# A change to a kernel

A Trainium2 kernel in raw Bass. Each change is traced through the code before it is run; then its result is given, and at the end why.

## The inputs

From the reference program:

~~~python
D_MODEL = 1024
BATCH = 1
SEQ = 512
DEPTH = 1
CHUNK = 64
D_MIX = D_MODEL
D_GMLP = D_MIX // 2
GMLP_GROUPS = 4
GMLP_GROUP_DIM = D_GMLP // GMLP_GROUPS
GMLP_BLOCK = 128
D_SB = D_MIX - D_GMLP
SB_HEADS = 8
SB_HEAD_DIM = D_SB // SB_HEADS
SB_QBLOCK = 128
N_EXPERTS = 64
TOP_K = 8
N_GROUPS = 8
TOPK_GROUPS = 4
D_EXPERT = D_MODEL // 4
D_SHARED = D_EXPERT
ROUTED_SCALE = 2.5
EPS = 1e-6
D_IN = 2 * D_GMLP + 3 * D_SB
kernel_name = 'hybrid_gmlp_stickbreak_moe_block'
_drawn_inputs = setup_inputs
def setup_inputs(seed: int = 0) -> dict:
    key = jax.random.key(seed)
    ks = jax.random.split(key, 24)
    n = lambda k, shape, s: jax.random.normal(k, shape, jnp.float32) * s
    L, D, E, F = DEPTH, D_MODEL, N_EXPERTS, D_EXPERT
    return {
        'x': n(ks[0], (BATCH, SEQ, D), 1.0),
        'c': n(ks[1], (BATCH, D), 1.0),
        'w_ada': n(ks[2], (L, D, 6 * D), 0.5 * D ** -0.5),
        'b_ada': n(ks[3], (L, 6 * D), 0.02),
        'g_pre_mix': 1.0 + n(ks[4], (L, D), 0.02),
        'w_in': n(ks[5], (L, D, D_IN), D ** -0.5),
        'ln_sgu_g': 1.0 + n(ks[6], (L, D_GMLP), 0.02),
        'ln_sgu_b': n(ks[7], (L, D_GMLP), 0.02),
        'w_spatial': n(ks[8], (L, GMLP_GROUPS, GMLP_BLOCK, GMLP_BLOCK), GMLP_BLOCK ** -0.5),
        'b_spatial': 1.0 + n(ks[9], (L, GMLP_GROUPS, GMLP_BLOCK), 0.1),
        'g_branch': 1.0 + n(ks[10], (L, D_MIX), 0.02),
        'w_out': n(ks[11], (L, D_MIX, D), D_MIX ** -0.5),
        'g_post_mix': 1.0 + n(ks[12], (L, D), 0.02),
        'g_pre_ffn': 1.0 + n(ks[13], (L, D), 0.02),
        'w_router': n(ks[14], (L, D, E), D ** -0.5),
        'router_bias': n(ks[15], (L, E), 0.01),
        'w_gate': n(ks[16], (L, E, D, F), D ** -0.5),
        'w_up': n(ks[17], (L, E, D, F), D ** -0.5),
        'w_down': n(ks[18], (L, E, F, D), F ** -0.5),
        'ws_gate': n(ks[19], (L, D, D_SHARED), D ** -0.5),
        'ws_up': n(ks[20], (L, D, D_SHARED), D ** -0.5),
        'ws_down': n(ks[21], (L, D_SHARED, D), D_SHARED ** -0.5),
        'g_post_ffn': 1.0 + n(ks[22], (L, D), 0.02),
    }
def setup_inputs(seed=0):
    import zlib
    import numpy as np
    out = dict(_drawn_inputs(seed))
    spreads = {}
    factors = {'g_pre_mix': 3.143,
     'ln_sgu_g': 6.824,
     'ln_sgu_b': 7.047,
     'g_branch': 4.027,
     'g_post_mix': 3.784,
     'g_post_ffn': 8.0}
    for name, (base, spread) in spreads.items():
        noise = np.random.default_rng([zlib.crc32(name.encode()), seed]).standard_normal(out[name].shape)
        drawn = base * np.exp(spread * noise) if base else spread * noise
        out[name] = __import__('jax').numpy.asarray(drawn.astype(out[name].dtype))
    for name, factor in factors.items():
        out[name] = (out[name] * factor).astype(out[name].dtype)
    return out
~~~

## The kernel

This version passes the check below. Parts that the changes do not touch are left out, as marked.

~~~python
from contextlib import ExitStack
import concourse.bass as bass
from concourse import mybir
F32 = mybir.dt.float32
F32R = mybir.dt.float32r
BF16 = mybir.dt.bfloat16
I32 = mybir.dt.int32
ALU = mybir.AluOpType
ACT = mybir.ActivationFunctionType
AX_X = mybir.AxisListType.X
P = 128
D = 1024
T = 512
TT = T // P
# ... lines 15 to 19 left out
HEADS = 8
HD = 64
CHUNK = 64
E = 64
# ... lines 24 to 32 left out
BANK = 512
# ... lines 34 to 39 left out
def block_kernel(nc, x, c, w_ada, b_ada, g_pre_mix, w_in, ln_sgu_g, ln_sgu_b, w_spatial, b_spatial,
                 g_branch, w_out, g_post_mix, g_pre_ffn, w_router, router_bias, w_gate, w_up,
                 w_down, ws_gate, ws_up, ws_down, g_post_ffn, out):
    with ExitStack() as ctx:
        def sem(name):
            return ctx.enter_context(nc.semaphore(name))
# ... lines 46 to 56 left out
        acc = at("acc", [P, 2, D], F32, 16 * KB)
        grow = at("grow", [P, D], F32, 24 * KB)
# ... lines 59 to 73 left out
        h2t = at("h2t", [P, KD, T], F32, 120 * KB)
        vv = at("vv", [P, TT, 512], F32, 128 * KB)
        wsd = at("wsd", [P, KF, D], F32, 40 * KB)
        ga1 = at("ga1", [P, D], F32, 0)
# ... lines 78 to 99 left out
        scores = at("scores", [P, TT, E], F32, 184 * KB)
# ... lines 101 to 128 left out
        ones = small("ones", [P, P], F32)
# ... lines 130 to 179 left out
        ps = ctx.enter_context(nc.psum_tensor("ps", [P, 8 * BANK], F32))
        def bank(b, n=1):
            return ps[:, b * BANK:(b + n) * BANK]
# ... lines 183 to 189 left out
        row_in = sem("row_in")
        grow_in = sem("grow_in")
        ada_in = [sem(f"ada_in{s}") for s in range(ADA_SLOTS)]
        sh_mm = sem("sh_mm")
        sh_ok = sem("sh_ok")
        ada_used = sem("ada_used")
# ... lines 196 to 218 left out
        row_ok = sem("row_ok")
# ... lines 220 to 231 left out
        og_tr = sem("og_tr")
        og_ev = sem("og_ev")
        og_lo = sem("og_lo")
# ... lines 235 to 310 left out
        wg_v = w_gate.rearrange("e (p k) f -> e p (k f)", k=KD)
        wu_v = w_up.rearrange("e (p k) f -> e p (k f)", k=KD)
        wd_v = w_down.rearrange("e (p k) n -> e p (k n)", k=KF)
# ... lines 314 to 322 stand in the diff
        COLG = [2 * DG, 2 * DG + 512, 2 * DG + 1024, DG, 0]
        PIECES = 2 * len(COLG)
        H1_BANK = [0, 1, 2, 3, 4, 5, 6, 4]
# ... lines 326 to 331 stand in the diff
        OV = 2 * BANK
        ZOFF = {3: 0, 2: 512, 0: 896, 1: 1024}
        ZW = {t: P * (t + 1) for t in range(TT)}
# ... lines 335 to 344 left out
        def _(sp):
            sp.dma_start(c_col[:, :], c.rearrange("(p k) -> p k", k=KD)).then_inc(c_in, 16)
            for t in range(TT):
                sp.dma_start(xs[:, t, :], x[t * P:(t + 1) * P, :]).then_inc(x_in[t], 16)
            def load_win(i):
                g, h = i // 2, i % 2
                sp.dma_start(wraw[:, i % 2], win_v[:, KH * h:KH * (h + 1), COLG[g]:COLG[g] + 512])\
                  .then_inc(win_first[i], 16)
            for n in range(4 * len(CHUNKS)):
                g, q = ada_piece(n)
# ... lines 355 to 372 stand in the diff
            for j in range(KH):
                sp.dma_start(woraw[:, 2 * j:2 * j + 2, :], wo_v[:, 2 * j:2 * j + 2, :]).then_inc(wo_in[j], 16)
            def load_gate_up(e, s):
                sp.dma_start(raw[:, s, 0, :], wg_v[bass.ds(e, 1)].rearrange("e p f -> p (e f)")).then_inc(wg_in[s], 16)
                sp.dma_start(raw[:, s, 1, :], wu_v[bass.ds(e, 1)].rearrange("e p f -> p (e f)")).then_inc(wu_in[s], 16)
            def load_down(e, s):
                sp.dma_start(rawd[:, s].rearrange("p k n -> p (k n)"), wd_v[bass.ds(e, 1)].rearrange("e p f -> p (e f)"))\
                  .then_inc(wd_in[s], 16)
            for t in range(TT):
                sp.wait_ge(h2_ok, t + 1)
                sp.dma_start(h_rows[t * P:(t + 1) * P, :], h2p[:, t % 2].rearrange("p k q -> p (k q)"))\
# ... lines 384 to 387 left out
            def split_done(b):
                if isinstance(b, int) and b == 0:
                    sp.wait_ge(lo_pool, 2)
                else:
                    sp.wait_ge(lo_dve, b * 2)
            split_done(0)
            load_gate_up(2, 0)
            sp.wait_ge(sdn_mm, TT)
# ... lines 396 to 398 left out
            def refill(i, s, e, e_down):
                split_done(num(*after(i, s, -2)))
                load_gate_up(e, s)
                sp.wait_ge(dn_mm, num(*after(i, s, -3)))
                load_down(e_down, s)
            with sp.Fori(2, E // 2) as i:
                for s in range(SLOTS):
                    refill(i, s, num(i, s), num(i - 1, s))
            sp.wait_ge(over_ok, 1)
            m = sp.value_load(npair[0:1, 0:1], min_val=0, max_val=OVER // 2)
            with sp.If(m > 0):
                with sp.Fori(E // 2, m + E // 2) as i:
                    for s in range(SLOTS):
                        e = sp.value_load(eid[0:1, bass.ds(num(i, s), 1)], min_val=0, max_val=E - 1)
                        e_down = sp.value_load(eid[0:1, bass.ds(num(i - 1, s), 1)], min_val=0, max_val=E - 1)
                        refill(i, s, e, e_down)
            for s in range(SLOTS):
                e_down = sp.value_load(eid[0:1, bass.ds(m * 2 + (E - 2 + s), 1)], min_val=0, max_val=E - 1)
                sp.wait_ge(dn_mm, m * 2 + (E - 3 + s))
                load_down(e_down, s)
            for s in range(SLOTS):
                sp.wait_ge(scattered[s], m * 16 + 16 * (E // 2))
            for t in range(TT):
                for g in range(2):
                    sp.dma_start(yall[:, t, 4 * g:4 * g + 4], y_v[t][:, 4 * g:4 * g + 4]).then_inc(y_in[2 * t + g], 16)
            for t in range(TT):
                for hf in range(2):
                    cols = slice(hf * 512, (hf + 1) * 512)
                    sp.wait_ge(out_ok, 2 * t + hf + 1)
                    sp.dma_start(out[t * P:(t + 1) * P, cols], xs[:, t, cols]).then_inc(out_done, 16)
            sp.wait_ge(out_done, 16 * 2 * TT)
        @block.gpsimd
        def _(gp):
# ... lines 432 to 440 left out
            gp.memset(ones[:, :], 1.0)
# ... lines 442 to 484 left out
            gp.wait_ge(o_mm, HEADS)
# ... lines 486 to 531 left out
            with gp.If(n > 0):
                with gp.Fori(0, n) as j:
                    e = gp.value_load(eid[0:1, bass.ds(j + E, 1)], min_val=0, max_val=E - 1)
                    gp.tensor_tensor(posb[:, :, bass.ds(j + E, 1)].rearrange("p t b -> p (t b)"),
                                     posb[:, :, bass.ds(e, 1)].rearrange("p t b -> p (t b)"),
                                     offs[:, bass.ds(j, 1)].to_broadcast([P, TT]), ALU.add).then_inc(fill_step, 1)
# ... lines 538 to 555 left out
        def _(ac):
            A = nc.scalar.activation
# ... lines 558 to 562 left out
            def load(dst, src):
                ac.dma_start(dst, src).then_inc(vec_in, 16)
            def load_row(dst, src):
                ac.dma_start(dst, src).then_inc(row_in, 16)
# ... lines 567 to 571 left out
            A(sc_col[:, :], c_col[:, :], ACT.Silu).then_inc(sc_ok, 1)
            roots = [0]
            def take_root(st, c0=0, c1=TT):
                roots[0] += 1
                ac.wait_ge(var_ok, roots[0])
                A(root[:, st, c0:c1], var[:, st, c0:c1], ACT.Sqrt).then_inc(root_ok, 1)
            for t in range(TT):
                ac.wait_ge(x_in[t], 16)
                ins = A(junk[:, :], xs[:, t, :], ACT.Square, accum_out=stat[:, ST_X, t:t + 1])
# ... lines 581 to 583 left out
            for t in range(TT):
                A(z1[:, t].rearrange("p k q -> p q k"), xs[:, t, :].rearrange("p (q k) -> p q k", k=KD),
                  ACT.Copy, scale=rs[:, ST_X, t:t + 1]).then_inc(z_ok, 1)
            def piece_high(i):
# ... lines 588 to 593 left out
                A(wphi[:, i % 2], wraw[:, i % 2], ACT.Copy).then_inc(wphi_ok, 1)
            ac.wait_ge(sh_mm, 4)
            A(sh_row[:, :], bank(5, 2)[0:1, :], ACT.Copy).then_inc(sh_ok, 1)
            piece_high(0)
            ac.wait_ge(ab_ok, 1)
            for k in range(KD):
                ac.wait_ge(h1_tr, k + 1)
                if k >= 2:
                    ac.wait_ge(h1_dve, k - 1)
# ... lines 603 to 608 stand in the diff
                    if g == 0:
                        ins = A(qt[:, m, :], src, ACT.Copy, scale=HD ** -0.5)
                    elif g == 1:
                        ins = A(kt[:, m, :], src, ACT.Copy)
                    elif g == 2:
                        ins = A(vv[:, m, :], src, ACT.Copy)
                    else:
                        ins = A(v_sb[:, m, :], src, ACT.Gelu_apprx_tanh, accum_out=stat[:, ST_VS, m:m + 1])
                    ins.then_inc(proj_ev, 1)
            def u_out(n):
                ac.wait_ge(u_mm, n + 1)
                A(u_sb[:, n, :], bank(6 + n % 2), ACT.Gelu_apprx_tanh).then_inc(u_ev, 1)
            def og_out(n):
                if n == 0:
                    ac.wait_ge(rs_g_ok, 1)
                ac.wait_ge(g_mm, n + 1)
                t, hf = n // 2, n % 2
                A(og[:, t, hf * 512:(hf + 1) * 512], bank(6 + n % 2), ACT.Copy, scale=rs[:, ST_G, t:t + 1])\
# ... lines 627 to 632 stand in the diff
                if h >= 1:
                    ac.wait_ge(att_ok, h)
                A(rest[:, :], ps[:, 0:1280], ACT.Sigmoid, scale=-1.0).then_inc(beta_ok, 1)
            def weights_out(h):
# ... lines 637 to 639 left out
                A(at_sb[:, :], ps[:, AT0:AT0 + 1280], ACT.Copy).then_inc(a_ok, 1)
            def pair_out(ct):
                ac.wait_ge(o_mm, 2 * ct + 2)
                if ct >= 2:
                    ac.wait_ge(o_lo, ct)
                A(sq[:, :] if ct else sqacc[:, :], bank(5), ACT.Square)
                A(mixhi[1][:, ct, :], bank(5), ACT.Copy, scale=gb[:, 4 + ct:5 + ct]).then_inc(o_ev, 1)
            def wo_high(j):
                ac.wait_ge(wo_in[j], 16)
                A(wohi[:, 2 * j:2 * j + 2, :], woraw[:, 2 * j:2 * j + 2, :], ACT.Copy).then_inc(wohi_ok, 1)
            def gated_out(k):
                ac.wait_ge(og_tr, k + 1)
                A(mixhi[0][:, k, :], bank(6 + k % 2), ACT.Copy, scale=gb[:, k:k + 1]).then_inc(og_ev, 1)
# ... lines 653 to 655 left out
            ac.wait_ge(ada_used, 4)
            load_row(lng[:, :], ln_sgu_g.partition_broadcast(P))
            load_row(lnb[:, :], ln_sgu_b.partition_broadcast(P))
            load_row(ga1[:, :], b_ada[GA1 * D:(GA1 + 1) * D].partition_broadcast(P))
            load_row(a2[:, :], b_ada[SC2 * D:(SC2 + 1) * D].partition_broadcast(P))
            load_row(b2[:, :], b_ada[SH2 * D:(SH2 + 1) * D].partition_broadcast(P))
            load_row(ga2[:, :], b_ada[GA2 * D:(GA2 + 1) * D].partition_broadcast(P))
            load_row(rb[:, :], router_bias.partition_broadcast(P))
            ac.dma_start(grow[:, :], g_post_mix.partition_broadcast(P)).then_inc(grow_in, 16)
            piece_high(3)
# ... lines 666 to 674 stand in the diff
            sigmoids(0)
            ac.wait_ge(vmean_ok, 1)
            for t in range(TT):
                ins = A(junk_v[:, :], v_sb[:, t, :], ACT.Square, accum_out=stat[:, ST_V, t:t + 1])
# ... lines 679 to 683 left out
            u_out(2)
            weights_out(0)
            u_out(3)
            sigmoids(2)
# ... lines 688 to 693 stand in the diff
            weights_out(2)
            gated_out(2)
            gated_out(3)
            ac.wait_ge(og_ok, GROUPS)
            for t in range(TT):
# ... lines 699 to 717 stand in the diff
                if t >= 1:
                    ac.wait_ge(sact_ok, t)
                A(sg[:, :], bank(SH_BANK[t])[:, 0:F], ACT.Silu).then_inc(ssg_ok, 1)
            def shared_evac(t):
# ... lines 722 to 724 left out
                A(sht[:, t % 2], bank(6)[:, 0:F].rearrange("p (k q) -> p k q", k=KF), ACT.Copy)\
                    .then_inc(sat_ev, 1)
            def shared_rows(t):
                ac.wait_ge(sdn_mm, t + 1)
                A(ysh[t][:, :], bank(4, 2), ACT.Copy).then_inc(sdn_ev, 1)
            def high(i, s, half):
# ... lines 731 to 736 left out
                A(whi[:, s, :, cols], raw[:, s, :, cols], ACT.Copy).then_inc(hi_ok, 1)
            def squares_s(t):
                ac.wait_ge(wo_o, t + 1)
                A(junk_s[:, :], og[:, t, :], ACT.Square, accum_out=stat[:, ST_S, t:t + 1]).then_inc(sumsq, 1)
            def squares_o(t):
                ac.wait_ge(wo_x, t + 1)
                A(junk_o[:, :], xs[:, t, :], ACT.Square, accum_out=stat[:, ST_O, t:t + 1]).then_inc(sumsq, 1)
            def rows_out(t):
                ac.wait_ge(h2_tr, t + 1)
                A(h2t[:, :, t * P:(t + 1) * P], bank(S_BANK[t], 2).rearrange("p (k q) -> p k q", k=KD), ACT.Copy)\
                    .then_inc(h2_ev, 1)
            def silu(i, s):
                ac.wait_ge(gu_mm, num(i, s) + 1)
                A(sg[:, :], bank(GU_BANK[s])[:, 0:F], ACT.Silu).then_inc(silu_ok, 1)
            def ht_high(i, s):
                ac.wait_ge(ht_tr, num(i, s) + 1)
                A(hthi[s][:, :, :], bank(0, 2).rearrange("p (k q) -> p k q", k=KD), ACT.Copy).then_inc(hthi_ok, 1)
            def act_rows(i, s):
                ac.wait_ge(at_tr, num(i, s) + 1)
                A(actt[:, :, :], bank(3)[:, 0:F].rearrange("p (k q) -> p k q", k=KF), ACT.Copy).then_inc(actt_ok, 1)
            def y_out(i, s):
# ... lines 758 to 760 left out
                A(ysb[s][:, :], bank(4, 2), ACT.Copy).then_inc(y_ok, 1)
# ... lines 762 to 776 left out
                if t >= 1:
                    rows_out(t - 1)
            take_root(ST_O, TT - 1, TT)
# ... lines 780 to 786 stand in the diff
            high(0, 0, 0)
            high(0, 0, 1)
            shared_rows(0)
# ... lines 790 to 818 left out
            A(root[:, ST_O, 0:1], ones[:, 0:1], ACT.Sqrt).then_inc(root_set, 1)
            ac.wait_ge(root_set, 1)
            for t in range(TT):
                ac.wait_ge(ysum_ok, t + 1)
                A(junk[:, :], yall[:, t, 3, :], ACT.Square, accum_out=stat[:, ST_S, t:t + 1]).then_inc(sumsq, 1)
                take_root(ST_S, t, t + 1)
        @block.tensor
        def _(pe):
            mm = pe.matmul
# ... lines 828 to 834 left out
            def shift_row(n):
                _, q = ada_piece(n)
                pe.wait_ge(ada_in[ADA_SLOT[n]], 16 * ada_count(n))
                for r in range(2):
                    k = 2 * q + r
                    for hf in range(2):
                        ins = mm(bank(5 + hf)[0:1, :], sc_col[:, k:k + 1], ada[ADA_SLOT[n]][:, r, hf * 512:(hf + 1) * 512],
                                 start=(k == 0), stop=(k == KD - 1))
                ins.then_inc(sh_mm, 1)
            pe.wait_ge(sc_ok, 1)
            for n in range(FIRST // 2):
# ... lines 846 to 851 left out
            for k in range(KD):
                ins = mm(ps[:, 7 * BANK + KD + k:7 * BANK + KD + k + 1], shifts[:, k, :], ones[0:1, 0:1],
# ... lines 854 to 856 left out
            cols = acc[:, 0, :].rearrange("p (q k) -> p k q", k=KD)
            for k in range(KD):
                ins = mm(ps[:, 7 * BANK + k:7 * BANK + k + 1], cols[:, k, :], ones[:, 0:1], start=True, stop=True)
            ins.then_inc(mod_mm, 1)
            for k in range(5, KD - 1):
                h1_transposes(k)
            pe.wait_ge(h1_act, H1_BANK[KD - 1] + 1)
# ... lines 864 to 873 stand in the diff
                g, h = i // 2, i % 2
                pe.wait_ge(wplo_dve, i + 1)
                pe.wait_ge(wplo_pool, i + 1)
                if i < 2:
                    pe.wait_ge(h1_dve, KH * (i + 1))
                for m in range(4):
                    if h == 0 and g >= 1:
                        pe.wait_ge(proj_ev, 4 * (g - 1) + m + 1)
                    for k in range(KH):
                        wh, wl = wphi[:, i % 2, k, :], wplo[:, i % 2, k, :]
                        hh, hl = h1hi[:, KH * h + k, :], h1lo[:, KH * h + k, :]
                        for n, (w, x_) in enumerate(((wh, hh), (wl, hh), (wh, hl))):
                            if g < 2:
                                st, mv = w[:, m * P:(m + 1) * P], x_
                            else:
                                st, mv = x_[:, m * P:(m + 1) * P], w
                            ins = mm(bank(m), st, mv, start=(h == 0 and k == 0 and n == 0),
# ... lines 891 to 899 stand in the diff
                    pe.wait_ge(wplo_pool, i + 1)
                    h = i % 2
                    for k in range(KH):
# ... lines 903 to 905 left out
                        for j, (w, x_) in enumerate(((wh, hh), (wl, hh), (wh, hl))):
                            ins = mm(bank(6 + n % 2), x_, w, start=(h == 0 and k == 0 and j == 0),
                                     stop=(h == 1 and k == KH - 1 and j == 2))
                ins.then_inc(u_mm, 1)
            def mix(g):
# ... lines 911 to 916 left out
                mm(bank(6 + g % 2), wspt[:, g, :], v_sb[:, :, g * P:(g + 1) * P], start=True, stop=True)\
                    .then_inc(mixed_mm, 1)
            def gated_tr(k):
                if k < 2:
                    pe.wait_ge(og_ok, 3 + k)
                else:
                    pe.wait_ge(og_lo, k - 1)
                for t in range(TT):
                    ins = transpose(bank(6 + k % 2)[:, t * P:(t + 1) * P], u_sb[:, t, k * P:(k + 1) * P])
                ins.then_inc(og_tr, 1)
# ... lines 927 to 933 stand in the diff
                for k in range(4):
                    for j, (m_, w) in enumerate(((mixhi, wohi), (mixhi, wolo), (mixlo, wohi))):
                        ins = mm(bank(6 + n % 2), m_[0][:, k, t * P:(t + 1) * P], w[:, k, hf * 512:(hf + 1) * 512],
                                 start=(k == 0 and j == 0), stop=(k == 3 and j == 2))
                ins.then_inc(g_mm, 1)
            project(0)
            project(1)
# ... lines 941 to 943 left out
                ins = transpose(bank(4)[:, g * P:(g + 1) * P], wsp[:, g, :])
            ins.then_inc(wsp_tr, 1)
            project(2)
# ... lines 947 to 958 stand in the diff
                    pe.wait_ge(proj_ev, 16)
                else:
                    pe.wait_ge(beta_ok, 2 * h)
                for t in (3, 2, 0, 1):
                    mm(ps[:, ZOFF[t]:ZOFF[t] + ZW[t]], qt[r0:r0 + HD, ct, t * P:(t + 1) * P],
                       kt[r0:r0 + HD, ct, 0:ZW[t]], start=(t != 0), stop=True, skip_group_check=True)
                for t in (3, 2, 0, 1):
                    o = ZOFF[t] + P * t
                    ins = mm(ps[:, o:o + P], identb[:, :], negmask[:, :], start=False, stop=True,
                             skip_group_check=True)
                ins.then_inc(z_mm, 1)
            def weights_tr(h):
                pe.wait_ge(att_ok, h + 1)
                pe.wait_ge(beta_ok, min(2 * h + 4, 2 * HEADS))
                if h >= 1:
                    pe.wait_ge(a_ok, h)
                for t in range(TT):
                    for j in range(t + 1):
                        o = AT0 + AOFF[j] + P * (t - j)
                        i = ZOFF[t] + P * j
                        ins = transpose(ps[:, o:o + P], beta[:, h % 2, i:i + P])
                ins.then_inc(att_tr, 1)
            def values_mm(h):
# ... lines 982 to 985 left out
                for j in range(TT):
                    ins = mm(bank(5)[r0:r0 + HD, j * P:T], vv[:, j, h * HD:(h + 1) * HD],
# ... lines 988 to 990 left out
            def filler(h, part):
                if h < 2:
                    u_chunk(2 * h + part)
                elif h == 2:
                    mix(2 * part)
                    mix(2 * part + 1)
# ... lines 997 to 1013 stand in the diff
                ins = mm(ps[:, 6 * BANK + t:6 * BANK + t + 1], sqacc[:, t * P:(t + 1) * P], ones[:, 0:1],
                         start=True, stop=True)
            ins.then_inc(ss_mm, 1)
            def out_s(t):
# ... lines 1018 to 1022 left out
                for hf in range(2):
                    for k in range(4):
                        for j, (m_, w) in enumerate(((mixhi, wohi), (mixhi, wolo), (mixlo, wohi))):
                            ins = mm(bank(S_BANK[t] + hf), m_[1][:, k, t * P:(t + 1) * P],
                                     w[:, 4 + k, hf * 512:(hf + 1) * 512],
                                     start=(k == 0 and j == 0), stop=(k == 3 and j == 2))
                ins.then_inc(wo_mm, 1)
            def h2_transposes(t):
                pe.wait_ge(h2_ok, t + 1)
                for k in range(KD):
                    ins = transpose(ps[:, S_BANK[t] * BANK + k * P:S_BANK[t] * BANK + (k + 1) * P],
                                    h2p[:, t % 2, k, :])
                ins.then_inc(h2_tr, 1)
# ... lines 1036 to 1042 stand in the diff
            def shared_up(t):
                if t < 2:
                    pe.wait_ge(h2_ev, t + 1)
                for k in range(KD):
                    ins = mm(bank(SH_BANK[t]), h2t[:, k, t * P:(t + 1) * P], wsgu[:, :, k, :],
                             start=(k == 0), stop=(k == KD - 1))
                ins.then_inc(sgu_mm, 1)
# ... lines 1050 to 1058 left out
            def shared_down(t):
# ... lines 1060 to 1062 left out
                for hf in range(2):
                    for k in range(KF):
                        ins = mm(bank(4 + hf), sht[:, t % 2, k, :], wsd[:, k, hf * 512:(hf + 1) * 512],
                                 start=(k == 0), stop=(k == KF - 1))
                ins.then_inc(sdn_mm, 1)
            def positions():
                pe.wait_ge(sel_ok, 1)
                for t in range(TT):
                    for t2 in range(t + 1):
                        ins = mm(ps[:, 7 * BANK + t * E:7 * BANK + (t + 1) * E], (ustrb if t2 == t else onesb)[:, :],
                                 selb[:, t2, :], start=(t2 == 0), stop=(t2 == t))
                ins.then_inc(cnt_mm, 1)
            def tokens():
                for t in range(TT):
                    ins = mm(ps[0:E, OV:OV + 1], selb[:, t, :], onesb[:, 0:1], start=(t == 0), stop=(t == TT - 1))
                ins.then_inc(count_mm, 1)
            def indices(i, s):
                pe.wait_ge(onehot_ok, num(i, s) + 1)
                for t in range(TT):
                    ins = mm(ps[:, 7 * BANK:7 * BANK + VC], s_onehot[:, t, :], vcur[:, t, :],
                             start=(t == 0), stop=(t == TT - 1))
                ins.then_inc(idx_mm, 1)
            def rows_in(i, s):
# ... lines 1086 to 1088 left out
                for k in range(KD):
                    ins = transpose(ps[:, k * P:(k + 1) * P], hg[s][:, k, :])
                ins.then_inc(ht_tr, 1)
            def gate_up(i, s, k0, k1):
                if k0 == 0:
                    pe.wait_ge(htlo_ok, num(i, s) + 1)
                for k in range(k0, k1):
# ... lines 1096 to 1102 left out
                    mm(out_, hthi[s][:, k, :], hi, start=(k == 0), stop=False)
                    mm(out_, hthi[s][:, k, :], lo, start=False, stop=False)
                    ins = mm(out_, htlo[s][:, k, :], hi, start=False, stop=(k == KD - 1))
                if k1 == KD:
                    ins.then_inc(gu_mm, 1)
            def acts_tr(i, s):
                pe.wait_ge(act_ok, num(i, s) + 1)
                for k in range(KF):
                    ins = transpose(ps[:, 3 * BANK + k * P:3 * BANK + (k + 1) * P], act_s[:, k, :])
                ins.then_inc(at_tr, 1)
            def down(i, s):
# ... lines 1114 to 1117 left out
                for hf in range(2):
                    for k in range(KF):
                        ins = mm(bank(4 + hf), actt[:, k, :], rawd[:, s, k, hf * 512:(hf + 1) * 512],
# ... lines 1121 to 1128 left out
                down(*after(i, s, -1))
            for t in range(TT):
                out_s(t)
            h2_transposes(0)
# ... lines 1133 to 1139 stand in the diff
            router(1)
# ... lines 1141 to 1146 stand in the diff
            shared_down(0)
            shared_tr(1)
            positions()
            tokens()
            shared_down(1)
            indices(0, 0)
            shared_up(3)
# ... lines 1154 to 1161 left out
            mm(ps[0:E, OV + 1:OV + 2], ustrb[0:E, 0:E], extb[:, :], start=True, stop=True)
            mm(ps[0:1, OV + 2:OV + 3], extb[:, :], onesb[0:E, 0:1], start=True, stop=True).then_inc(start_mm, 1)
            rows_in(0, 1)
            pe.wait_ge(selx_ok, 1)
            mm(ps[0:1, OV + 64:OV + 64 + OVER], iote[:, :], selx[:, :], start=True, stop=True)
            mm(ps[:, OV + 128:OV + 128 + OVER], ones[0:E, :], jm[:, :], start=True, stop=True).then_inc(over_mm, 1)
# ... lines 1168 to 1181 left out
            def part_sum(t):
# ... lines 1183 to 1186 left out
                for n, rows in enumerate(terms):
# ... lines 1188 to 1191 left out
                    for hf in range(2):
                        ins = mm(bank(b0 + hf), ident[:, :], rows[:, hf * 512:(hf + 1) * 512],
# ... lines 1194 to 1198 left out
        def _(v):
# ... lines 1200 to 1207 left out
            def factor(st, width, c0=0, c1=TT, src=None, wait=True):
# ... lines 1209 to 1212 left out
                V.tensor_scalar(vv_, stat[:, st, c0:c1] if src is None else src, 1.0 / width, EPS,
                                ALU.mult, ALU.add).then_inc(var_ok, 1)
# ... lines 1215 to 1219 left out
                then(V.tensor_scalar(nt[:, c0:c1], nt[:, c0:c1], -0.5, 1.5, ALU.mult, ALU.add))
                then(V.tensor_tensor(r, r, nt[:, c0:c1], ALU.mult))
            v.wait_ge(sc_ok, 1)
            def weigh_piece(n):
                ch, q = ada_piece(n)
                a = 0 if n < FIRST else ch % 2
                if q == 0 and n >= FIRST:
                    v.wait_ge(mod_mm, ch - 1 if ch > 2 else 2)
                v.wait_ge(ada_in[ADA_SLOT[n]], 16 * ada_count(n))
                for r in range(2):
                    k = 2 * q + r
                    src = ada[ADA_SLOT[n]][:, r, :]
                    if k == 0:
                        ins = V.tensor_scalar(acc[:, a, :], src, sc_col[:, 0:1], None, ALU.mult)
                    else:
                        ins = V.scalar_tensor_tensor(out=acc[:, a, :], in0=src, scalar=sc_col[:, k:k + 1],
                                                     in1=acc[:, a, :], op0=ALU.mult, op1=ALU.add)
                    if r == 0:
                        then(ins)
                    else:
                        ins.then_inc(ada_used, 1)
                        v.wait_ge(ada_used, q + 1 if n < FIRST else n - 3)
# ... lines 1242 to 1247 left out
            def gated_low(k):
                v.wait_ge(og_ev, k + 1)
                low_out(0, k, bank(6 + k % 2)).then_inc(og_lo, 1)
            factor(ST_X, D)
            v.sem_inc(rs_x_ok, 1)
            for n in range(FIRST // 2, FIRST):
# ... lines 1254 to 1257 left out
            m = ps[:, 7 * BANK:7 * BANK + 2 * KD]
            then(V.scalar_tensor_tensor(out=a1c[:, :], in0=m[:, 0:KD], scalar=1.0, in1=bsc[:, :],
                                        op0=ALU.add, op1=ALU.add))
            then(V.tensor_tensor(a1c[:, :], a1c[:, :], gpm[:, :], ALU.mult))
            V.tensor_tensor(b1c[:, :], m[:, KD:2 * KD], bsh[:, :], ALU.add).then_inc(ab_ok, 1)
            v.wait_ge(ab_ok, 1)
            def piece_low(i):
                v.wait_ge(wphi_ok, i + 1)
                V.tensor_tensor(wplo[:, i % 2, 0:KH // 2], wraw[:, i % 2, 0:KH // 2],
                                wphi[:, i % 2, 0:KH // 2].bitcast(F32), ALU.subtract).then_inc(wplo_dve, 1)
            for k in range(KD):
                v.wait_ge(h1_act, k + 1)
                then(V.tensor_copy(h1hi[:, k, :], h1f[:, k % 2]))
                V.tensor_tensor(h1lo[:, k, :], h1f[:, k % 2], h1hi[:, k, :].bitcast(F32), ALU.subtract)\
                    .then_inc(h1_dve, 1)
                if k == KH - 1:
                    piece_low(0)
# ... lines 1275 to 1284 stand in the diff
                    ins = V.tensor_tensor(dst[:, :], dst[:, :], grow[:, :], ALU.mult)
                ins.then_inc(row_ok, 1)
            def gate(g):
                v.wait_ge(mixed_mm, g + 1)
                V.scalar_tensor_tensor(out=u_sb[:, :, g * P:(g + 1) * P],
                                       in0=bank(6 + g % 2).rearrange("p (t q) -> p t q", t=TT),
                                       scalar=bsp[:, g:g + 1], in1=u_sb[:, :, g * P:(g + 1) * P],
                                       op0=ALU.add, op1=ALU.mult).then_inc(og_ok, 1)
            def v_norm():
                factor(ST_V, DG)
                for t in range(TT):
# ... lines 1296 to 1298 left out
                    ins = V.tensor_tensor(v_sb[:, t, :], v_sb[:, t, :], lnb[:, :], ALU.add)
                    ins.then_inc(vn_ok, 1) if t == TT - 1 else then(ins)
            def attend(h):
                v.wait_ge(beta_ok, 2 * h + 2)
                then(V.tensor_tensor_scan(rest[:, ::-1], rest[:, ::-1], restart[:, ::-1], 1.0, ALU.mult, ALU.max))
                V.tensor_tensor(beta[:, h % 2, 0:1279], beta[:, h % 2, 0:1279], rest[:, 1:1280], ALU.mult)\
                    .then_inc(att_ok, 1)
            def pair_low(ct):
                v.wait_ge(o_ev, ct + 1)
                if ct >= 1:
                    then(V.tensor_tensor(sqacc[:, :], sqacc[:, :], sq[:, :], ALU.add))
                low_out(1, ct, bank(5)).then_inc(o_lo, 1)
            def weigh(*pieces):
# ... lines 1312 to 1340 stand in the diff
                ins = V.tensor_scalar(v_sb[:, t, :], v_sb[:, t, :], nt[:, t:t + 1], None, ALU.add)
            ins.then_inc(vmean_ok, 1)
            v.wait_ge(restart_ok, 1)
            attend(0)
            v_norm()
            attend(1)
            v.wait_ge(u_ev, TT)
            gate(0)
            gate(1)
# ... lines 1350 to 1355 stand in the diff
            gated_low(2)
# ... lines 1357 to 1367 stand in the diff
            v.sem_inc(rs_sb_ok, 1)
            def project_out(t):
                v.wait_ge(wo_mm, t + 1)
                v.wait_ge(g_ev, 2 * t + 2)
                o = og[:, t, :]
                V.scalar_tensor_tensor(out=o, in0=bank(S_BANK[t], 2), scalar=rs[:, ST_X, t:t + 1], in1=o,
                                       op0=ALU.mult, op1=ALU.add).then_inc(wo_o, 1)
                v.wait_ge(wo_o, t + 1)
            def residual(t):
                o = otmp[:, t % 2, :]
                then(V.tensor_tensor(o, og[:, t, :], ga1[:, :], ALU.mult))
                factor(ST_S, D, t, t + 1)
                V.scalar_tensor_tensor(out=xs[:, t, :], in0=o, scalar=rs[:, ST_S, t:t + 1], in1=xs[:, t, :],
                                       op0=ALU.mult, op1=ALU.add).then_inc(wo_x, 1)
                v.wait_ge(wo_x, t + 1)
                then(V.tensor_tensor(o, xs[:, t, :], a2[:, :], ALU.mult))
            def second_norm(t):
# ... lines 1385 to 1388 left out
                V.scalar_tensor_tensor(out=h2p[:, t % 2].rearrange("p k q -> p q k"),
# ... lines 1390 to 1392 left out
                                       op0=ALU.mult, op1=ALU.add).then_inc(h2_ok, 1)
# ... lines 1394 to 1408 left out
            then(V.tensor_tensor(biased[:, :, :], scores[:, :, :],
                                 rb[:, :].unsqueeze(1).to_broadcast([P, TT, E]), ALU.add))
# ... lines 1411 to 1414 left out
            then(V.tensor_tensor(gs[:, :, :], top2[:, :, :, 0], top2[:, :, :, 1], ALU.add))
# ... lines 1416 to 1426 left out
            then(V.tensor_tensor(gcmp[:, :, :, :], gcmp[:, :, :, :], gcmp2[:, :, :, :], ALU.add))
            then(V.tensor_reduce(gm[:, :, :], gcmp[:, :, :, :], AX_X, ALU.add))
# ... lines 1429 to 1433 left out
            then(V.tensor_scalar(gm[:, :, :], gm[:, :, :], -NEG, NEG, ALU.mult, ALU.add))
            then(V.tensor_tensor(masked[:, :, :].rearrange("p t (g e) -> p t g e", g=EG),
                                 masked[:, :, :].rearrange("p t (g e) -> p t g e", g=EG), gmb, ALU.add))
# ... lines 1437 to 1444 left out
            then(V.tensor_tensor(gates[:, :, 0:E], scores[:, :, :], sel[:, :, :], ALU.mult))
            then(V.tensor_reduce(wsum[:, :], gates[:, :, 0:E], AX_X, ALU.add))
# ... lines 1447 to 1451 left out
            for t in range(TT):
                ins = V.tensor_tensor_scan(rank[:, t, :], ones[:, 0:E], sel[:, t, :], 0.0, ALU.mult, ALU.add)
# ... lines 1454 to 1462 left out
            then(V.scalar_tensor_tensor(out=posm[:, :, :],
                                        in0=ps[:, 7 * BANK:7 * BANK + TT * E].rearrange("p (t e) -> p t e", t=TT),
                                        scalar=1.0, in1=sel[:, :, :], op0=ALU.add, op1=ALU.mult))
            then(V.tensor_scalar(posb[:, :, 0:E], posm[:, :, :], -1.0, None, ALU.add))
            def over_count():
                v.wait_ge(count_mm, 1)
                cnt = ps[0:E, OV:OV + 1]
                then(V.tensor_scalar(ext[:, 0:1], cnt, 128.5, None, ALU.is_gt))
                for lim in (256.5, 384.5):
                    then(V.scalar_tensor_tensor(out=ext[:, 0:1], in0=cnt, scalar=lim, in1=ext[:, 0:1],
                                                op0=ALU.is_gt, op1=ALU.add))
                V.tensor_copy(extb[:, :], ext[:, 0:1]).then_inc(ext_ok, 1)
            def over_select():
                v.wait_ge(start_mm, 1)
                then(V.tensor_copy(ext[:, 1:2], ps[0:E, OV + 1:OV + 2]))
                then(V.tensor_copy(nover[:, :], ps[0:1, OV + 2:OV + 3]))
                then(V.tensor_scalar(npair[:, :], nover[:, :], 1.0, None, ALU.add))
# ... lines 1480 to 1484 left out
                then(V.scalar_tensor_tensor(out=jm[:, :], in0=tmp32[:, :], scalar=1.0, in1=selx[:, :],
                                            op0=ALU.add, op1=ALU.mult))
                V.tensor_scalar(jm[:, :], jm[:, :], -float(P), None, ALU.mult).then_inc(selx_ok, 1)
            def over_tables():
                v.wait_ge(over_mm, 1)
                V.tensor_copy(offs[:, :], ps[:, OV + 128:OV + 128 + OVER])
                V.tensor_copy(eid[:, E:E + OVER], ps[0:1, OV + 64:OV + 64 + OVER]).then_inc(over_ok, 1)
# ... lines 1492 to 1504 left out
            def tables(i, s):
# ... lines 1506 to 1510 left out
                V.tensor_reduce(both, ps[:, 7 * BANK:7 * BANK + VC].rearrange("p (a c) -> p a c", a=2),
                                AX_X, ALU.add).then_inc(slotv_ok, 1)
                v.wait_ge(slotv_ok, b + 1)
                V.tensor_scalar(col(destr, b), both[:, 0:1], -1.0, float(NO_ROW), ALU.mult, ALU.add)\
# ... lines 1515 to 1578 left out
            def add_rows(t):
# ... lines 1580 to 1582 left out
                for r in Y_DVE:
                    then(V.tensor_tensor(y, y, yall[:, t, r, :], ALU.add))
                v.wait_ge(ypart_mm, t + 1)
                V.tensor_tensor(y, y, bank(Y_BANK[t], 2), ALU.add).then_inc(ysum_ok, 1)
                v.wait_ge(ysum_ok, t + 1)
                then(V.tensor_tensor(yall[:, t, 0, :], y, ga2[:, :], ALU.mult))
            def rows_done(t):
                factor(ST_S, D, t, t + 1)
                for hf in range(2):
                    cols = slice(hf * 512, (hf + 1) * 512)
                    V.scalar_tensor_tensor(out=xs[:, t, cols], in0=yall[:, t, 0, cols], scalar=rs[:, ST_S, t:t + 1],
                                           in1=xs[:, t, cols], op0=ALU.mult, op1=ALU.add).then_inc(out_ok, 1)
# ... lines 1595 to 1597 left out
_INS = ['x', 'c', 'w_ada', 'b_ada', 'g_pre_mix', 'w_in', 'ln_sgu_g', 'ln_sgu_b', 'w_spatial', 'b_spatial',
        'g_branch', 'w_out', 'g_post_mix', 'g_pre_ffn', 'w_router', 'router_bias', 'w_gate', 'w_up',
        'w_down', 'ws_gate', 'ws_up', 'ws_down', 'g_post_ffn']
# ... lines 1601 to 1617 left out
~~~

## The check

Each version is built for the chip and then run in the instruction-level simulator with its race detector on. The run must end, and the outputs must be finite and agree with the reference within bounds. A version can fail by a data race, a semaphore race, a deadlock, NaN or inf, wrong values, a read of memory that it has not written, or a refusal by the build. The simulator fills memory that was never written with NaN and refuses most reads of bytes that still belong to an earlier tile.

## Change 1, to the kernel above

~~~diff
--- before.py
+++ after.py
@@ -314,9 +314,11 @@
         y_v = y_rows.rearrange("(t p r) n -> t p r n", r=TOPK, p=P)
         SC1, SH1, GA1, SC2, SH2, GA2 = 1, 0, 2, 4, 3, 5
         FIRST = 8
-        ADA_SLOT = [0, 1, 2, 3, 4, 5, 0, 1] + [6 + n % 2 for n in range(FIRST, 24)]
+        ADA_SLOT = [0, 1, 2, 3, 4, 5, 0, 1, 2, 3, 4, 5, 1, 6, 7, 2, 1, 6, 7, 2, 1, 6, 7, 1]
         def ada_piece(n):
             return n // 4, n % 4
+        def ada_last(n):
+            return max(i for i in range(n) if ADA_SLOT[i] == ADA_SLOT[n])
         def ada_count(n):
             return ADA_SLOT[:n + 1].count(ADA_SLOT[n])
         CHUNKS = [SH1, SC1, GA1, SC2, SH2, GA2]
@@ -326,6 +328,8 @@
         S_BANK = [0, 2, 4, 6]
         SH_BANK = [1, 3, 1, 3]
         AT0 = 1280
+        MOD_BANK = {2: 6, 3: 6, 4: 6, 5: 3}
+        FILL = {4: ((0,), (1,)), 5: ((2,), (3,)), 6: ((), (4,)), 7: ((), (5,)), 8: ((6,), ())}
         GU_BANK = [6, 2]
         Y_BANK = [0, 2, 6, 0]
         Y_PE, Y_DVE = (0, 1, 2, 4), (5, 6, 7)
@@ -355,18 +359,14 @@
                 if n == FIRST:
                     load_win(0)
                     load_win(1)
-                if n in (6, 7):
-                    sp.wait_ge(sh_mm, n - 5)
-                elif n == FIRST:
+                if ADA_SLOT[n] >= 6 and n < 15:
                     sp.wait_ge(h1_tr, KD)
-                elif n >= FIRST + 2:
-                    sp.wait_ge(ada_used, n - 5)
-                if n == 16:
-                    sp.wait_ge(row_ok, 1)
-                    sp.dma_start(grow[:, :], g_pre_ffn.partition_broadcast(P)).then_inc(grow_in, 16)
-                if n == 21:
-                    sp.wait_ge(row_ok, 2)
-                    sp.dma_start(grow[:, :], g_post_ffn.partition_broadcast(P)).then_inc(grow_in, 16)
+                elif n >= 6:
+                    m = ada_last(n)
+                    if m < FIRST // 2:
+                        sp.wait_ge(sh_mm, m + 1)
+                    else:
+                        sp.wait_ge(ada_used, m - 3)
                 sp.dma_start(ada[ADA_SLOT[n]][:, :, :], ada_v[:, 2 * q:2 * q + 2, CHUNKS[g] * D:(CHUNKS[g] + 1) * D])\
                   .then_inc(ada_in[ADA_SLOT[n]], 16)
             sp.wait_ge(u_mm, TT)
@@ -603,6 +603,7 @@
                 A(h1f[:, k % 2], bank(H1_BANK[k]), ACT.Identity, bias=b1c[:, k:k + 1], scale=a1c[:, k:k + 1])\
                     .then_inc(h1_act, 1)
             def evacuate(g):
+                ac.wait_ge(ada_used, (6, 7, 8, 16)[g])
                 for m in range(4):
                     ac.wait_ge(proj_mm, 8 * g + 4 + m + 1)
                     src = bank(m)
@@ -627,6 +628,8 @@
                     .then_inc(g_ev, 1)
             def sigmoids(h):
                 ac.wait_ge(z_mm, h + 1)
+                if h == 0:
+                    ac.wait_ge(ada_used, 19)
                 if h >= 2:
                     ac.wait_ge(att_tr, h - 1)
                 A(beta[:, h % 2], ps[:, 0:1280], ACT.Sigmoid).then_inc(beta_ok, 1)
@@ -666,9 +669,13 @@
             piece_high(4)
             evacuate(1)
             piece_high(5)
+            ac.wait_ge(row_ok, 1)
+            ac.dma_start(grow[:, :], g_pre_ffn.partition_broadcast(P)).then_inc(grow_in, 16)
             piece_high(6)
             evacuate(2)
             piece_high(7)
+            ac.wait_ge(row_ok, 2)
+            ac.dma_start(grow[:, :], g_post_ffn.partition_broadcast(P)).then_inc(grow_in, 16)
             piece_high(8)
             evacuate(3)
             piece_high(9)
@@ -688,6 +695,7 @@
             weights_out(1)
             wo_high(0)
             wo_high(1)
+            pair_out(0)
             sigmoids(3)
             gated_out(0)
             gated_out(1)
@@ -699,19 +707,21 @@
                 ins = A(junk_v[:, :], u_sb[:, t, :], ACT.Square, accum_out=stat[:, ST_G, t:t + 1])
                 ins.then_inc(sumsq, 1) if t == TT - 1 else then(ins)
             take_root(ST_G)
-            pair_out(0)
             for h in range(4, HEADS):
-                n = 2 * (h - 4)
+                if h % 2 == 1:
+                    pair_out((h - 3) // 2)
                 sigmoids(h)
-                og_out(n)
+                for n in FILL[h][0]:
+                    og_out(n)
                 weights_out(h - 1)
-                og_out(n + 1)
+                for n in FILL[h][1]:
+                    og_out(n)
                 if h < 6:
                     wo_high(h - 2)
-                if h % 2 == 1:
-                    pair_out((h - 3) // 2)
             weights_out(HEADS - 1)
+            og_out(6)
             pair_out(3)
+            og_out(7)
             take_root(ST_X)
             def shared_silu(t):
                 ac.wait_ge(sgu_mm, t + 1)
@@ -780,7 +790,7 @@
             shared_silu(0)
             rows_out(TT - 1)
             ac.wait_ge(lg_mm, 1)
-            A(scores[:, :, :], ps[:, 2 * BANK:2 * BANK + TT * E].rearrange("p (t e) -> p t e", t=TT),
+            A(scores[:, :, :], ps[:, 0:TT * E].rearrange("p (t e) -> p t e", t=TT),
               ACT.Sigmoid).then_inc(sig_ok, 1)
             shared_evac(0)
             shared_silu(1)
@@ -864,10 +874,10 @@
             h1_transposes(KD - 1)
             def modulation_row(ch):
                 pe.wait_ge(acc_ok, ch)
-                if ch > 2:
+                if 2 < ch < 5:
                     pe.wait_ge(row_ok, ch - 2)
                 for hf in range(2):
-                    ins = mm(bank(6 + hf), ones[:, :], acc[:, ch % 2, hf * 512:(hf + 1) * 512],
+                    ins = mm(bank(MOD_BANK[ch] + hf), ones[:, :], acc[:, ch % 2, hf * 512:(hf + 1) * 512],
                              start=True, stop=True)
                 ins.then_inc(mod_mm, 1)
             def project(i):
@@ -891,9 +901,9 @@
                                      stop=(h == 1 and k == KH - 1 and n == 2))
                     ins.then_inc(proj_mm, 1)
             def u_chunk(n):
-                if n < 2:
-                    pe.wait_ge(row_ok, 4)
-                else:
+                if n == 0:
+                    pe.wait_ge(row_ok, 3)
+                elif n >= 2:
                     pe.wait_ge(u_ev, n - 1)
                 for i in (8, 9):
                     pe.wait_ge(wplo_dve, i + 1)
@@ -927,7 +937,7 @@
             def out_g(n):
                 t, hf = n // 2, n % 2
                 if n < 2:
-                    pe.wait_ge(og_lo, 3 + n)
+                    pe.wait_ge(og_lo, 4)
                     pe.wait_ge(wolo_ok, 2)
                 else:
                     pe.wait_ge(g_ev, n - 1)
@@ -947,12 +957,11 @@
             project(3)
             modulation_row(2)
             project(4)
+            project(5)
             modulation_row(3)
-            project(5)
             project(6)
             modulation_row(4)
             project(7)
-            modulation_row(5)
             def scores_mm(h):
                 r0, ct = HD * (h % 2), h // 2
                 if h == 0:
@@ -997,17 +1006,25 @@
                 elif h == 3:
                     gated_tr(2 * part)
                     gated_tr(2 * part + 1)
-                elif h < HEADS:
-                    out_g(2 * (h - 4) + part)
+                else:
+                    for n in FILL[h][part]:
+                        out_g(n)
             for h in range(HEADS + 1):
                 if h < HEADS:
                     scores_mm(h)
-                filler(h, 0)
+                    filler(h, 0)
+                if h == 0:
+                    modulation_row(5)
+                elif h == 1:
+                    pe.wait_ge(row_ok, 4)
                 if h >= 1:
                     weights_tr(h - 1)
+                if h == HEADS:
+                    filler(h, 0)
                 filler(h, 1)
                 if h >= 1:
                     values_mm(h - 1)
+            out_g(2 * TT - 1)
             pe.wait_ge(o_lo, 4)
             pe.wait_ge(g_ev, 2 * TT - 1)
             for t in range(TT):
@@ -1036,7 +1053,7 @@
             def router(t):
                 pe.wait_ge(h2_ev, t + 1)
                 for k in range(KD):
-                    ins = mm(ps[:, 2 * BANK + t * E:2 * BANK + (t + 1) * E], h2t[:, k, t * P:(t + 1) * P],
+                    ins = mm(ps[:, t * E:(t + 1) * E], h2t[:, k, t * P:(t + 1) * P],
                              wr[:, k, :], start=(k == 0), stop=(k == KD - 1))
                 if t == TT - 1:
                     ins.then_inc(lg_mm, 1)
@@ -1133,7 +1150,6 @@
             pe.wait_ge(wsgu_in, 32)
             shared_up(0)
             h2_transposes(1)
-            shared_up(1)
             pe.wait_ge(wr_in, 16)
             router(0)
             h2_transposes(2)
@@ -1141,6 +1157,7 @@
             h2_transposes(3)
             router(2)
             router(3)
+            shared_up(1)
             shared_tr(0)
             shared_up(2)
             pe.wait_ge(wsd_in, 16)
@@ -1275,10 +1292,10 @@
             def mod_row(ch, dst, gain, plus_one):
                 v.wait_ge(mod_mm, ch + 1)
                 if plus_one:
-                    ins = V.scalar_tensor_tensor(out=dst[:, :], in0=bank(6, 2), scalar=1.0, in1=dst[:, :],
+                    ins = V.scalar_tensor_tensor(out=dst[:, :], in0=bank(MOD_BANK[ch], 2), scalar=1.0, in1=dst[:, :],
                                                  op0=ALU.add, op1=ALU.add)
                 else:
-                    ins = V.tensor_tensor(dst[:, :], bank(6, 2), dst[:, :], ALU.add)
+                    ins = V.tensor_tensor(dst[:, :], bank(MOD_BANK[ch], 2), dst[:, :], ALU.add)
                 if gain:
                     then(ins)
                     v.wait_ge(grow_in, 16 * gain)
@@ -1312,29 +1329,30 @@
                 for n in pieces:
                     weigh_piece(n)
             piece_low(1)
+            weigh(8, 9)
             piece_low(2)
-            weigh(8, 9, 10)
+            weigh(10, 11)
             v.wait_ge(wsp_tr, 1)
             then(V.tensor_copy(wspt[:, :, :], bank(4).rearrange("p (g q) -> p g q", g=GROUPS)))
             V.memset(wspt[CHUNK:P, :, 0:CHUNK], 0.0).then_inc(wsp_ok, 1)
             piece_low(3)
-            weigh(11, 12, 13)
+            weigh(12, 13)
+            v.wait_ge(row_in, 16 * 7)
+            mod_row(2, ga1, 1, False)
             piece_low(4)
             weigh(14, 15)
-            v.wait_ge(row_in, 16 * 7)
-            mod_row(2, ga1, 1, False)
             piece_low(5)
             weigh(16, 17)
             mod_row(3, a2, 2, True)
+            piece_low(6)
             weigh(18, 19)
-            piece_low(6)
+            piece_low(7)
             weigh(20, 21)
-            piece_low(7)
-            weigh(22, 23)
             mod_row(4, b2, 0, False)
             piece_low(8)
+            weigh(22, 23)
+            piece_low(9)
             mod_row(5, ga2, 3, False)
-            piece_low(9)
             v.wait_ge(proj_ev, 16)
             then(V.tensor_scalar(nt[:, :], stat[:, ST_VS, :], -1.0 / DG, None, ALU.mult))
             for t in range(TT):
@@ -1350,6 +1368,7 @@
             attend(2)
             gate(2)
             gate(3)
+            pair_low(0)
             gated_low(0)
             gated_low(1)
             attend(3)
@@ -1357,11 +1376,10 @@
             gated_low(3)
             factor(ST_G, DG)
             v.sem_inc(rs_g_ok, 1)
-            pair_low(0)
             for h in range(4, HEADS):
-                attend(h)
                 if h % 2 == 1:
                     pair_low((h - 3) // 2)
+                attend(h)
             pair_low(3)
             v.wait_ge(ss_mm, 1)
             factor(ST_X, DG, src=ps[:, 6 * BANK:6 * BANK + TT], wait=False)
~~~

### Trace

Step 1. The hunks in order.
- `ADA_SLOT`, `ada_last`: pieces 8 to 23 now also use slots 1 to 5.
- `MOD_BANK`, `FILL`: chunk 5's modulation uses banks 3-4; the out_g order becomes a table.
- SP: per-slot waits on `sh_mm`/`ada_used`; the grow reloads leave this queue.
- ACT: `evacuate` and `sigmoids(0)` wait on `ada_used`; grow reloads follow `row_ok`; `pair_out` and `og_out` move; scores are read from ps columns 0-255.
- PE: `modulation_row` placement and waits, `u_chunk`, `out_g`, the head loop, the router bank, `shared_up(1)`.
- DVE: `mod_row` banks, the weigh/piece_low interleave, `pair_low` placement.

Step 2. Slot reloads. `weigh_piece(n)` leaves `ada_used` at n-3; `shift_row(n)` for n = 0..3 leaves `sh_mm` at n+1.
- n=6 (slot 0, last 0) waits sh_mm 1. n=7 waits 2, n=8 (slot 2) 3, n=9 (slot 3) 4.
- n=10 (last 4) waits ada_used 1; n=11 waits 2; n=12 (slot 1, last 7) waits 4.
- n=13 and 14 are the first uses of slots 6 and 7 and wait h1_tr KD.
- n=15 waits 5, n=16 (last 12) waits 9, n=19 (last 15) waits 12, n=22 (last 18) waits 15, n=23 (last 20) waits 17.

Every reload follows the completed read of its slot. Each slot has its own `ada_in`, with one DMA in flight, so the Trainium skill's warning (DMA engines) about two DMAs sharing a semaphore is met.

Step 3. Do later tenants of slots 1-5 overwrite pieces still needed? The addresses are mostly left out. The waits are `(6, 7, 8, 16)[g]`: 6 is piece 9 (last of slot 3), 7 is piece 10 (slot 4), 8 is piece 11 (slot 5), 16 is piece 19 (last of slot 2). That suits qt, kt, vv and v_sb taking slots 3, 4, 5 and 2, each 8 KiB if shaped like vv.
Slot 1 ends with piece 23. The first u_out follows u_mm 1, which needs wplo_dve 10; `piece_low(9)` sits after `weigh(22, 23)` on DVE. `sigmoids(0)` waits 19, which is piece 22, the last of slot 7, and covers slot 6. Other overlays cannot be checked from the printed lines.

Step 4. Does the new interleave deadlock?
- evacuate(0) wants ada_used 6: weigh(8, 9) follows piece_low(1) and needs no evacuation.
- piece_low(2) and weigh(10, 11) give acc_ok 2; piece_low(3) lets project(3) finish; PE then runs modulation_row(2), so mod_row(2) sees mod_mm 3.
- ACT's `row_ok` 1 after piece_high(5) needs only that, and releases the second grow load.
- piece_low(4), weigh(14, 15), piece_low(5): project(5) completes and modulation_row(3) has acc_ok 3 and row_ok 1. mod_row(3) waits grow_in 32, issued before piece_high(6). ACT's `row_ok` 2 follows.
- weigh(20) needs mod_mm 4, already given. mod_row(4) needs project(6) (piece_low(6) done), acc_ok 4 from weigh(18, 19) and row_ok 2.
- evacuate(3) wants 16, also from weigh(18, 19), before piece_low(7).

No cycle appears. Each grow overwrite follows the `row_ok` of the multiply that read grow, and each grow_in count is awaited before the next load.

Step 5. modulation_row(5) writes banks 3-4 after scores_mm(0) and u_chunk(0). Bank 3's last projection was read before proj_ev 16, awaited in scores_mm(0). Bank 4's wspt copy is completed on DVE before the weighs that give acc_ok 5. Scores hold columns 0-1279, so banks 3-4 are clear of them. weights_tr(0) writes from AT0 = 1280, which reaches those banks, but `elif h == 1: pe.wait_ge(row_ok, 4)` comes first. mod_row(5) needs piece_low(9), whose inputs come from ACT before sigmoids(0). u_chunk(0) and (1) use banks 6 and 7, free at row_ok 3. No fault here.

Step 6. pair_out(0) before sigmoids(3). It needs o_mm 2, from values_mm(1) in PE trip h=2, after mix 2 and 3. values_mm(1)'s attention weights come from weights_out(1), earlier on ACT. The mixes need gate(0) and gate(1), which precede attend(2) on DVE; attend(2)'s beta comes from sigmoids(2), already issued. PE's scores_mm(3) is not required. pair_low(0) after gate(3) then has its o_ev. The addresses of sqacc and mixhi[1] are unseen, so their earlier write is the residual uncertainty.

Step 7. Heads 4 to 8.
- h=4: out_g(0) waits og_lo 4, which covers all of mixlo[0]; og_out(0), weights_out(3), og_out(1); values_mm(3) closes the trip.
- h=5: pair_out(1) has o_mm 4; DVE runs pair_low(1) after attend(4), then attend(5), whose beta follows sigmoids(5). That sigmoid needs only attend(4).
- h=6: out_g(4) after weights_tr(5), waiting g_ev 3.
- h=7: pair_out(2) has o_mm 6 and o_lo 2; sigmoids(7) gives the beta_ok 16 that weights_tr(6) wants.
- h=8: weights_tr(7), out_g(6) with g_ev 5, values_mm(7), then out_g(7) with g_ev 6. ACT: weights_out(7), og_out(6), pair_out(3), og_out(7).

Each of out_g 0 to 7 is issued once, and FILL has keys 4 to 8. The chain runs to its end.

Step 8. og_out(7) now follows pair_out(3), so o_lo 4 no longer implies that bank 7 was read. ss_mm writes bank 6, protected by g_ev 7, which is og_out(6). Does out_s(3) overwrite bank 7 too soon? Its waits (lines 1018 to 1022) are left out. It must also respect DVE's ST_X read of bank 6, and `v.sem_inc(rs_sb_ok, 1)` follows a factor whose root is taken on ACT after og_out(7). A wait on that semaphore would cover both banks, but the wait is unseen, so this stays open though not shown as a fault.

Step 9. The router goes to bank 0. h2_transposes(0) used banks 0-1, and router(0) waits h2_ev 1, so rows_out(0) has read them. shared_up(0) holds bank 1. The four start groups in bank 0 run one after another, so no `first_mm` clears an open group (PSUM page). Sigmoid reads after lg_mm. tokens() in bank 2 follows h2_ev 2.
shared_up(1) in bank 3 also follows h2_ev 2; ACT asks for sgu_mm 2 only after scores. shared_up(2) reuses bank 1 after shared_tr(0). rows_in's transposes into bank 0 depend, through the selection, on the scores. This one is sound.

Step 10. No printed line yields a cycle, an unordered access or a stale value. New operands keep their engine and memory kinds. The riskiest access is modulation_row(5) in banks 3-4, closed by the `row_ok` 4 wait before weights_tr(0). Next come the unseen overlays and out_s(3)'s wait on bank 7; if either failed, the outcome would be a data race. The forecast is a pass.

Verdict before the run: it passes the check (chance of passing: 77 in 100).

### Result

The version passed the check. It also gave the right result on a Trainium2 chip.

## Why change 1 passed

A near version failed with a data race:

~~~text
RaceCondition: Single-core race (core 0)
READ(mixghi_74) without proper synchronization with prior op WRITE(mixghi_74) which is Activation instruction #87, but this READ is only synchronized with Activation instructions through #86.
Prior Instruction I-1060 : ACT Activation wait:S[og_tr]>=4 out=[dt.float32r@mixghi_74_set+1536:[[2048, 128], [1, 512]]] in=[dt.float32@ps_set+3584:[[4096, 128], [1, 512]], 0, dt.float32@gb_152_set+3:[[8, 128], [1, 1]], 0] func=ActivationFunctionType.Copy  update:S[og_ev]++1
[cut]
~~~

From that version to this one:

~~~diff
--- before.py
+++ after.py
@@ -791,5 +791,5 @@
             rows_out(TT - 1)
             ac.wait_ge(lg_mm, 1)
-            A(scores[:, :, :], ps[:, 2 * BANK:2 * BANK + TT * E].rearrange("p (t e) -> p t e", t=TT),
+            A(scores[:, :, :], ps[:, 0:TT * E].rearrange("p (t e) -> p t e", t=TT),
               ACT.Sigmoid).then_inc(sig_ok, 1)
             shared_evac(0)
@@ -938,5 +938,5 @@
                 t, hf = n // 2, n % 2
                 if n < 2:
-                    pe.wait_ge(og_lo, 3 + n)
+                    pe.wait_ge(og_lo, 4)
                     pe.wait_ge(wolo_ok, 2)
                 else:
@@ -1054,5 +1054,5 @@
                 pe.wait_ge(h2_ev, t + 1)
                 for k in range(KD):
-                    ins = mm(ps[:, 2 * BANK + t * E:2 * BANK + (t + 1) * E], h2t[:, k, t * P:(t + 1) * P],
+                    ins = mm(ps[:, t * E:(t + 1) * E], h2t[:, k, t * P:(t + 1) * P],
                              wr[:, k, :], start=(k == 0), stop=(k == KD - 1))
                 if t == TT - 1:
~~~

One place where this restructuring can break is `out_g(0)`. Its loop over `k in range(4)` reads all four slices of `mixhi[0]` and `mixlo[0]`. `gated_low(k)` waits `og_ev` k + 1 and then increments `og_lo`, so `pe.wait_ge(og_lo, 4)` puts all four `gated_out` and `gated_low` results before the first matmul. That rule comes from the code.

The near version waited `og_lo` 3 + n, which is 3 for n = 0. It covers `gated_out(2)` but not `gated_out(3)`. The message names that write: offset 1536 is slice 3 of 512, `og_tr` is 4, the `gb` column is 3, and input 3584 is bank 7. The read is synchronized through Activation #86, and the write is #87. The part of the message shown does not print the reading instruction; it is likely the k = 3 matmul of `out_g(0)`.

The old kernel also had 3 + n. There `pair_out(0)` and `pair_low(0)` followed the gated work, and `values_mm(2)`, which reuses bank 5 before `out_g(0)`, likely waited on them; that wait is left out. This change moves both calls earlier, so that cover goes and the larger count is needed.

The trace in hindsight. Step 7 decided it, partly: it says `og_lo` 4 "covers all of mixlo[0]". The count is right, but `mixhi[0]`, the buffer in the message, goes unnamed, and neither the old 3 + n nor the moved `pair_out(0)` is linked to it.

Step 7 also has false words: sigmoids(5) "needs only attend(4)". It waits `z_mm` 6, `att_tr` 4 and `att_ok` 5; only the last is attend(4).

Step 10 ranks modulation_row(5) as riskiest and does not list the `og_lo` wait, which is where the near run failed.

Step 3's mapping of buffers to slots, step 6's sqacc address and step 8's out_s(3) wait rested on left-out lines. The pass shows no race there in the simulator, and the chip run gave the right result.

To carry over. When a consumer that reads several slices waits for fewer completions than slices, and the producers' neighbours are reordered, check that the semaphore count itself covers the last slice, since an indirect wait through another buffer may have been supplying the order.
